# Scheduling and buffer changes in the second layer's seven-product MLP: form pools, early fetches, in-place combination and timing of the form splits

A Trainium2 kernel in Tile, reviewed for correctness before it was run.

## The reference

~~~python
import math
import jax, jax.numpy as jnp
from jax import lax
import numpy as np
D_MODEL = 1024
BATCH = 1
SEQ = 512
DEPTH = 2
DEC_BATCH = 1
DEC_SEQ = 512
PAST_LEN = 128
N_MIXERS = 2
N_RET_LAYERS = (DEPTH + 1) // 2
N_ATT_LAYERS = DEPTH // 2
GRID_W = 64
ROPE_THETA = 10000.0
EPS = 1e-6
RET_HEADS = 4
RET_DK = D_MODEL // RET_HEADS
RET_DV = 2 * D_MODEL // RET_HEADS
RET_CHUNK = 128
RET_IN = 2 * RET_HEADS * RET_DK + 2 * RET_HEADS * RET_DV
ATT_HD = 128
ATT_Q_HEADS = D_MODEL // ATT_HD
ATT_KV_HEADS = 2
ATT_GROUP = ATT_Q_HEADS // ATT_KV_HEADS
ATT_IN = (ATT_Q_HEADS + 2 * ATT_KV_HEADS) * ATT_HD
ATT_BLOCK = 128
D_FF = 4 * D_MODEL
kernel_name = 'hybrid_retention_gqa_adaln_encoder'
def rmsnorm(x, g):
    xf = x.astype(jnp.float32)
    y = xf * lax.rsqrt(jnp.mean(xf * xf, axis=-1, keepdims=True) + EPS)
    return (y * g.astype(jnp.float32)).astype(x.dtype)
def axial_rope_tables(n_tokens, head_dim):
    rows = n_tokens // GRID_W
    row = jnp.repeat(jnp.arange(rows, dtype=jnp.float32), GRID_W)
    col = jnp.tile(jnp.arange(GRID_W, dtype=jnp.float32), rows)
    nf = head_dim // 4
    inv = ROPE_THETA ** (-jnp.arange(nf, dtype=jnp.float32) / nf)
    ar = row[:, None] * inv[None, :]
    ac = col[:, None] * inv[None, :]
    return (jnp.cos(ar), jnp.sin(ar), jnp.cos(ac), jnp.sin(ac))
def _rot(seg, cos, sin):
    a, b = jnp.split(seg, 2, axis=-1)
    cos = cos[:, None, :]
    sin = sin[:, None, :]
    return jnp.concatenate([a * cos - b * sin, a * sin + b * cos], axis=-1)
def apply_axial_rope(x, tables):
    cos_r, sin_r, cos_c, sin_c = tables
    xf = x.astype(jnp.float32)
    half = xf.shape[-1] // 2
    return jnp.concatenate([_rot(xf[..., :half], cos_r, sin_r),
                            _rot(xf[..., half:], cos_c, sin_c)], axis=-1)
def adaln(c, w, b):
    mod = jax.nn.silu(c.astype(jnp.float32)) @ w.astype(jnp.float32) + b.astype(jnp.float32)
    return [m[:, None, :] for m in jnp.split(mod, 6, axis=-1)]
def retention(h, w_in, decay_logit, w_out, rope):
    b, n, _ = h.shape
    f32 = jnp.float32
    proj = h @ w_in
    q, k, v, g = jnp.split(proj, [RET_HEADS * RET_DK, 2 * RET_HEADS * RET_DK,
                                  2 * RET_HEADS * RET_DK + RET_HEADS * RET_DV], axis=-1)
    q = apply_axial_rope(q.reshape(b, n, RET_HEADS, RET_DK), rope) * (RET_DK ** -0.5)
    k = apply_axial_rope(k.reshape(b, n, RET_HEADS, RET_DK), rope)
    v = v.reshape(b, n, RET_HEADS, RET_DV).astype(f32)
    nc = n // RET_CHUNK
    def to_chunks(t):
        return t.reshape(b, nc, RET_CHUNK, RET_HEADS, t.shape[-1]).transpose(1, 0, 3, 2, 4)
    qc, kc, vc = to_chunks(q), to_chunks(k), to_chunks(v)
    log_g = -jax.nn.softplus(-decay_logit.astype(f32))
    lf, lb = log_g[0], log_g[1]
    idx = jnp.arange(RET_CHUNK, dtype=f32)
    diff = idx[:, None] - idx[None, :]
    d_fwd = jnp.where(diff >= 0, jnp.exp(lf[:, None, None] * jnp.maximum(diff, 0.0)), 0.0)
    d_bwd = jnp.where(diff < 0, jnp.exp(lb[:, None, None] * jnp.maximum(-diff, 0.0)), 0.0)
    scores = jnp.einsum('nbhjd,nbhld->nbhjl', qc, kc) * (d_fwd + d_bwd)
    inner = jnp.einsum('nbhjl,nbhle->nbhje', scores, vc)
    qdec_f = jnp.exp(lf[:, None] * (idx + 1.0))[:, :, None]
    kdec_f = jnp.exp(lf[:, None] * (RET_CHUNK - 1.0 - idx))[:, :, None]
    cdec_f = jnp.exp(lf * RET_CHUNK)[:, None, None]
    qdec_b = jnp.exp(lb[:, None] * (RET_CHUNK - idx))[:, :, None]
    kdec_b = jnp.exp(lb[:, None] * idx)[:, :, None]
    cdec_b = jnp.exp(lb * RET_CHUNK)[:, None, None]
    def fwd_step(state, xs):
        qi, ki, vi = xs
        out = jnp.einsum('bhjd,bhde->bhje', qi * qdec_f, state)
        state = state * cdec_f + jnp.einsum('bhld,bhle->bhde', ki * kdec_f, vi)
        return state, out
    def bwd_step(state, xs):
        qi, ki, vi = xs
        out = jnp.einsum('bhjd,bhde->bhje', qi * qdec_b, state)
        state = state * cdec_b + jnp.einsum('bhld,bhle->bhde', ki * kdec_b, vi)
        return state, out
    state0 = jnp.zeros((b, RET_HEADS, RET_DK, RET_DV), f32)
    _, cross_f = lax.scan(fwd_step, state0, (qc, kc, vc))
    _, cross_b = lax.scan(bwd_step, state0, (qc, kc, vc), reverse=True)
    y = (inner + cross_f + cross_b).transpose(1, 0, 3, 2, 4).reshape(b, n, RET_HEADS, RET_DV)
    mu = jnp.mean(y, axis=-1, keepdims=True)
    var = jnp.mean(jnp.square(y - mu), axis=-1, keepdims=True)
    y = (y - mu) * lax.rsqrt(var + EPS)
    y = y.reshape(b, n, RET_HEADS * RET_DV) * jax.nn.silu(g.astype(f32))
    return y.astype(h.dtype) @ w_out
def attention(h, w_in, q_gain, k_gain, w_out, rope):
    b, n, _ = h.shape
    proj = h @ w_in
    q, k, v = jnp.split(proj, [ATT_Q_HEADS * ATT_HD, (ATT_Q_HEADS + ATT_KV_HEADS) * ATT_HD], axis=-1)
    q = apply_axial_rope(rmsnorm(q.reshape(b, n, ATT_Q_HEADS, ATT_HD), q_gain), rope) * (ATT_HD ** -0.5)
    k = apply_axial_rope(rmsnorm(k.reshape(b, n, ATT_KV_HEADS, ATT_HD), k_gain), rope)
    v = v.reshape(b, n, ATT_KV_HEADS, ATT_HD)
    qb_all = q.reshape(b, n // ATT_BLOCK, ATT_BLOCK, ATT_KV_HEADS, ATT_GROUP, ATT_HD).swapaxes(0, 1)
    def block(qb):
        s = jnp.einsum('bqhgd,bkhd->bhgqk', qb, k)
        p = jax.nn.softmax(s.astype(jnp.float32), axis=-1)
        return jnp.einsum('bhgqk,bkhd->bqhgd', p.astype(v.dtype), v)
    o = lax.map(block, qb_all)
    o = o.swapaxes(0, 1).reshape(b, n, ATT_Q_HEADS * ATT_HD)
    return o.astype(h.dtype) @ w_out
def mlp(h, w1, w2):
    return jnp.square(jax.nn.relu(h @ w1)) @ w2
def trunk(x, c, mod_w, mod_b, norm1_g, norm2_g, ret_w_in, ret_decay, ret_w_out,
          att_w_in, att_q_gain, att_k_gain, att_w_out, mlp_w1, mlp_w2, final_g):
    n = x.shape[1]
    rope_ret = axial_rope_tables(n, RET_DK)
    rope_att = axial_rope_tables(n, ATT_HD)
    for i in range(DEPTH):
        sh1, sc1, g1, sh2, sc2, g2 = adaln(c, mod_w[i], mod_b[i])
        h = (rmsnorm(x, norm1_g[i]) * (1.0 + sc1) + sh1).astype(x.dtype)
        j = i // N_MIXERS
        if i % N_MIXERS == 0:
            m = retention(h, ret_w_in[j], ret_decay[j], ret_w_out[j], rope_ret)
        else:
            m = attention(h, att_w_in[j], att_q_gain[j], att_k_gain[j], att_w_out[j], rope_att)
        x = (x + g1 * m).astype(x.dtype)
        h = (rmsnorm(x, norm2_g[i]) * (1.0 + sc2) + sh2).astype(x.dtype)
        x = (x + g2 * mlp(h, mlp_w1[i], mlp_w2[i])).astype(x.dtype)
    return rmsnorm(x, final_g)
def setup_inputs(seed: int = 0) -> dict:
    key = jax.random.key(seed)
    ks = jax.random.split(key, 18)
    f32 = jnp.float32
    def nrm(k, shape, fan_in):
        return jax.random.normal(k, shape, f32) * (fan_in ** -0.5)
    gam_f = 1.0 - 2.0 ** (-5.0 - np.arange(RET_HEADS))
    gam = np.stack([gam_f, gam_f[::-1]])
    base = jnp.asarray(np.log(gam / (1.0 - gam)), f32)
    ret_decay = base[None] + 0.1 * jax.random.normal(ks[9], (N_RET_LAYERS, 2, RET_HEADS), f32)
    return {
        'x_prompt': jax.random.normal(ks[0], (BATCH, SEQ, D_MODEL), f32),
        'x_sample': jax.random.normal(ks[1], (DEC_BATCH, DEC_SEQ, D_MODEL), f32),
        'c_prompt': jax.random.normal(ks[2], (BATCH, D_MODEL), f32),
        'c_sample': jax.random.normal(ks[3], (DEC_BATCH, D_MODEL), f32),
        'mod_w': nrm(ks[4], (DEPTH, D_MODEL, 6 * D_MODEL), D_MODEL),
        'mod_b': 0.02 * jax.random.normal(ks[5], (DEPTH, 6 * D_MODEL), f32),
        'norm1_g': 1.0 + 0.05 * jax.random.normal(ks[6], (DEPTH, D_MODEL), f32),
        'norm2_g': 1.0 + 0.05 * jax.random.normal(ks[7], (DEPTH, D_MODEL), f32),
        'ret_w_in': nrm(ks[8], (N_RET_LAYERS, D_MODEL, RET_IN), D_MODEL),
        'ret_decay': ret_decay,
        'ret_w_out': nrm(ks[10], (N_RET_LAYERS, RET_HEADS * RET_DV, D_MODEL), RET_HEADS * RET_DV),
        'att_w_in': nrm(ks[11], (N_ATT_LAYERS, D_MODEL, ATT_IN), D_MODEL),
        'att_q_gain': 1.0 + 0.05 * jax.random.normal(ks[12], (N_ATT_LAYERS, ATT_HD), f32),
        'att_k_gain': 1.0 + 0.05 * jax.random.normal(ks[13], (N_ATT_LAYERS, ATT_HD), f32),
        'att_w_out': nrm(ks[14], (N_ATT_LAYERS, ATT_Q_HEADS * ATT_HD, D_MODEL), ATT_Q_HEADS * ATT_HD),
        'mlp_w1': nrm(ks[15], (DEPTH, D_MODEL, D_FF), D_MODEL),
        'mlp_w2': nrm(ks[16], (DEPTH, D_FF, D_MODEL), D_FF),
        'final_g': 1.0 + 0.05 * jax.random.normal(ks[17], (D_MODEL,), f32),
    }
def reference(x_prompt, x_sample, c_prompt, c_sample, mod_w, mod_b, norm1_g, norm2_g,
              ret_w_in, ret_decay, ret_w_out, att_w_in, att_q_gain, att_k_gain, att_w_out,
              mlp_w1, mlp_w2, final_g):
    y_prompt = trunk(x_prompt, c_prompt, mod_w, mod_b, norm1_g, norm2_g, ret_w_in, ret_decay,
                     ret_w_out, att_w_in, att_q_gain, att_k_gain, att_w_out, mlp_w1, mlp_w2, final_g)
    y_sample = trunk(x_sample, c_sample, mod_w, mod_b, norm1_g, norm2_g, ret_w_in, ret_decay,
                     ret_w_out, att_w_in, att_q_gain, att_k_gain, att_w_out, mlp_w1, mlp_w2, final_g)
    return (y_prompt, y_sample)
_drawn_inputs = setup_inputs
def setup_inputs(seed=0):
    import zlib
    import numpy as np
    out = dict(_drawn_inputs(seed))
    spreads = {}
    factors = {'att_q_gain': 8.0, 'att_k_gain': 8.0}
    for name, (base, spread) in spreads.items():
        noise = np.random.default_rng([zlib.crc32(name.encode()), seed]).standard_normal(out[name].shape)
        drawn = base * np.exp(spread * noise) if base else spread * noise
        out[name] = __import__('jax').numpy.asarray(drawn.astype(out[name].dtype))
    for name, factor in factors.items():
        out[name] = (out[name] * factor).astype(out[name].dtype)
    return out
~~~

## The kernel before

This version passed the check below.

Parts that the change does not touch are left out, as marked.

~~~python
from contextlib import ExitStack, contextmanager
import concourse.bass as bass
import concourse.tile as tile
from concourse import mybir
from concourse._compat import with_exitstack
F32 = mybir.dt.float32
F32R = mybir.dt.float32r
BF16 = mybir.dt.bfloat16
I32 = mybir.dt.int32
AF = mybir.ActivationFunctionType
ALU = mybir.AluOpType
AX = mybir.AxisListType
P = 128
T = 512
KD = 8
EPS = 1e-6
POOL_MLP0 = (2, 4, 6)
POOL_ATT = (2, 4, 6)
POOL_MLP1 = (5, 7)
ORDER_FIRST = "q0 q1 z0 q2 z1 z2 q3 z3"
ORDER = "g1 g2 g3 q0 z0 q1 z1 q2 z2 z3 q3"
PACE = 0.55
SQ_W = 10
SQ_RAW = 3
SQ_SUM = 4
SQ_F = 12
HEADS_FIRST = 30
@with_exitstack
def kernel_body(
    ctx: ExitStack,
    tc: tile.TileContext,
    xs,
    cs,
    modw,
    modb,
    n1g,
    n2g,
    fg,
    wq0,
    wri,
    rdec,
    wro,
    wai,
    qgain,
    kgain,
    wao,
    w1,
    w2,
    ident_d,
    rope_r,
    rope_a,
    posneg,
    outs,
):
    nc = tc.nc
    act = nc.scalar.activation
    tt = nc.vector.tensor_tensor
    ts = nc.vector.tensor_scalar
    stt = nc.vector.scalar_tensor_tensor
    mm = nc.tensor.matmul
    strict = [True]
    def ld(dst, src):
        ins = nc.sync.dma_start(dst, src)
        if strict[0]:
            tc.keep_in_program_order(ins)
        ld.last = ins
    const = ctx.enter_context(tc.tile_pool(name="const", bufs=1))
    rp = ctx.enter_context(tc.tile_pool(name="rp", bufs=48))
    fp = ctx.enter_context(tc.tile_pool(name="fp", bufs=12))
    pp = ctx.enter_context(tc.tile_pool(name="pp", bufs=8))
    sm = ctx.enter_context(tc.tile_pool(name="sm", bufs=6))
    line = sm.tile([P, 16], F32, name="line", bufs=1)
    nc.vector.memset(line, 0.0)
    mixer = ExitStack()
    xfp = mixer.enter_context(tc.tile_pool(name="xfp", bufs=3))
    wp = mixer.enter_context(tc.tile_pool(name="wp", bufs=4))
    rawp = mixer.enter_context(tc.tile_pool(name="rawp", bufs=2))
    dp = mixer.enter_context(tc.tile_pool(name="dp", bufs=1))
    psa = ctx.enter_context(tc.tile_pool(name="psa", bufs=4, space=bass.MemoryType.PSUM))
    dram = ctx.enter_context(tc.tile_pool(name="dram", bufs=1, space=bass.MemoryType.DRAM))
    def rtile():
        return rp.tile([P, T], F32R, tag="r", name="r")
    def sftile():
        return rp.tile([P, T], F32, tag="r", name="rs")
    def ftile():
        return fp.tile([P, T], F32, tag="f", name="f")
    def r2tile():
        return r2p.tile([P, T], F32R, tag="r2", name="r2")
    def f2tile():
        return f2p.tile([P, T], F32, tag="f2", name="f2")
    ps = {}
    @contextmanager
    def banks_of(**tags):
        with ExitStack() as st:
            for t, n in tags.items():
                ps[t] = st.enter_context(tc.tile_pool(name="ps" + t, bufs=n, space=bass.MemoryType.PSUM))
            yield
            for t in tags:
                del ps[t]
    def bank(t):
        return ps[t].tile([P, T], F32, tag=t, name="p" + t)
    def mbank():
        return bank("m") if "m" in ps else abank()
    def ptile():
        return pp.tile([P, T], F32, tag="p", name="p")
    def xtile():
        return xfp.tile([P, T], F32, tag="x", name="xf")
    def abank():
        return psa.tile([P, T], F32, tag="a", name="pa")
    def small(w):
        return sm.tile([P, w], F32, tag=f"s{w}", name=f"s{w}")
    dec = const.tile([P, 8], F32)
    lg = const.tile([P, 8], F32)
    nc.scalar.dma_start(dec, rdec.to_broadcast([P, 8]))
    ident = const.tile([P, P], F32)
    ones = const.tile([P, P], F32)
    nc.vector.memset(ones, 1.0)
    mhalf = const.tile([P, 16], F32)
    nc.vector.memset(mhalf, -0.5)
    mb_sb = const.tile([P, 96], F32)
    gn_sb = const.tile([P, 5, KD], F32)
    bg, loaded = [], []
    pace = [0.0, 0.0]
    def bg_dot():
        if loaded:
            f, hv = loaded.pop()
            f(hv)
    def bg_load():
        if bg:
            f, g = bg.pop(0)
            loaded.append((g, f()))
    def tick(ins):
# ... lines 133 to 138 left out
    def flush():
        while bg or loaded:
            bg_dot()
            bg_load()
    sq = {}
    def rawtile():
        return sq["p"].tile([P, 1024], F32, tag="raw", name="rawq", bufs=SQ_RAW)
    def wtile():
        return sq["p"].tile([P, T], F32R, tag="w", name="wh", bufs=SQ_W)
    def sumtile():
        return sq["s"].tile([P, T], F32, tag="sum", name="sum")
    def sqtile():
        return sq["f"].tile([P, T], F32R, tag="sf", name="sf")
# ... lines 152 to 155 left out
    def piece(src, alloc=None):
        if sq:
            raw = rawtile()
            ld(raw, src)
            return [split(raw[:, t * T:(t + 1) * T], alloc or wtile) for t in range(2)]
        hi, lo, ins = load_piece(src)
        tick(ins)
        return hi, lo
    def load_piece(src):
        raw = rawp.tile([P, 1024], F32, tag="raw", name="raw")
        ld(raw, src)
        hi = wp.tile([P, 1024], F32R, tag="whi", name="whi")
        lo = wp.tile([P, 1024], F32R, tag="wlo", name="wlo")
# ... lines 169 to 171 left out
    def piece2(src, pages):
# ... lines 173 to 175 left out
        raw = rawp.tile([P, 1024], F32, tag="raw", name="raw")
        ld(raw, src)
        return [split(raw[:, t * T:(t + 1) * T]) for t in range(2)]
    def mm3(ps, a, b, first, last):
        mm(ps, a[0], b[0], start=first, stop=False)
        mm(ps, a[0], b[1], start=False, stop=False)
        return mm(ps, a[1], b[0], start=False, stop=last)
    def split(src_f32, alloc=None):
        alloc = alloc or rtile
        hi, lo = alloc(), alloc()
        split.last = act(hi, src_f32, AF.Copy)
        split.dve = tt(lo, src_f32, hi.bitcast(F32), ALU.subtract)
        return hi, lo
    def rsqrt_small(v, w, pool=False):
        y = small(w)
        if pool:
# ... lines 192 to 202 left out
        return y
    def fetch(src, alloc=xtile, eng=nc.gpsimd):
        t = alloc()
        eng.dma_start(t, src)
        return t
    class Stats:
        def __init__(self):
            self.acc, self.n = None, 0
        def add(self, x):
            if self.acc is None:
                self.acc = ftile()
                act(self.acc, x, AF.Square)
            else:
                sq = ftile()
                act(sq, x, AF.Square)
                tt(self.acc, self.acc, sq, ALU.add)
        def diag(self, st=None, pool=False):
            if st is None:
                st = mbank()
                for b in range(4):
                    mm(st[:, b:b + 1], self.acc[:, b * P:(b + 1) * P], ones[:, 0:1], start=True, stop=True)
            v = small(4)
            ts(v, st[:, 0:4], 1.0 / 1024, EPS, ALU.mult, ALU.add)
# ... lines 226 to 230 left out
            return dg
        def spread(self, dg, sb=False):
            bc = mbank()
            mm(bc, ones, dg, start=True, stop=True)
            if not sb:
                return bc
# ... lines 237 to 239 left out
    def modulate(x, s, b, bc):
        u = ftile()
        stt(u, x, s, bc, ALU.mult, ALU.mult)
        hi, lo = rtile(), rtile()
        act(hi, u, AF.Identity, bias=b)
        modulate.last = stt(lo, u, b, hi.bitcast(F32), ALU.add, ALU.subtract)
        return hi, lo
    def modulate_pool(x, s, b, bc):
        u, full, hi, lo = ftile(), ftile(), rtile(), rtile()
        nc.gpsimd.tensor_tensor(u, x, bc, ALU.mult)
        act(hi, u, AF.Identity, bias=b, scale=s)
# ... lines 251 to 258 left out
    def modulate_keep(x, s, b, bc, dst):
        u, full, hi, lo = ftile(), ftile(), rtile(), rtile()
        stt(u, x, s, bc, ALU.mult, ALU.mult)
        act(hi, u, AF.Identity, bias=b)
# ... lines 263 to 266 left out
    class Norm:
        def __init__(self, st, tiles, s, b, sb=False, pool=(), keep=None):
            self.pool, self.keep = pool, keep
            self.st, self.tiles, self.s, self.b, self.sb, self.h = st, tiles, s, b, sb, []
# ... lines 271 to 274 left out
        def m(self, n=KD):
            for k in range(len(self.h), min(KD, len(self.h) + n)):
                a = (self.tiles(k), self.s[:, k:k + 1], self.b[:, k:k + 1], self.bc)
                if self.keep is not None:
                    self.h.append(modulate_keep(*a, self.keep[k]))
                    continue
                f = modulate_pool if k in self.pool else modulate
                self.h.append(f(*a))
        def steps(self, per=2):
# ... lines 284 to 318 left out
    def dot(a, w, cb, k):
        for hf in range(2):
            junk = sm.tile([P, T], BF16, tag="junk", name="junk", bufs=1)
# ... lines 322 to 332 left out
    def new_col(layer, ch, s):
        modc[layer, ch, s] = const.tile([P, KD], F32, name=f"mc{layer}_{ch}_{s}")
    def mod_chunk(cb, layer, ch, seqs=(0, 1), alt=False):
        accs = {s: small(2 * KD) for s in seqs}
        for s in seqs:
# ... lines 338 to 372 left out
    def decay_strip(h, alloc=None):
        get = ld if alloc else nc.gpsimd.dma_start
        alloc = alloc or ftile
        d = dp.tile([P, 896], F32, tag="d", name="dstrip")
# ... lines 377 to 504 left out
    class Mlp:
# ... lines 506 to 529 left out
        def downs_stream(self, g, s, buf, st):
            g2 = modc[self.L, 5, s]
            for i in range(4):
                w = self.w2(g, i)
                for t in range(2):
                    o = 2 * i + t
                    xo = fetch(buf[o])
                    ps = mbank()
                    for k in range(4):
# ... lines 539 to 544 left out
        def group(self, g):
# ... lines 546 to 550 left out
            for i in range(4):
                w = self.w2(g, i)
                for s in range(2):
                    self.down(w, i, s)
        def ups(self, g, s, fs):
            if fs[0] == 0:
                self.hh[s] = []
# ... lines 558 to 563 left out
    def product(ps, w, form, first):
        n = len(form)
        for k in range(n):
            a, b = wk(w, k), form[k]
            more = dict(skip_group_check=not first)
            mm(ps, a[0], b[0], start=first and k == 0, stop=False, **more)
            mm(ps, a[0], b[1], start=False, stop=False, **more)
            mm(ps, a[1], b[0], start=False, stop=k == n - 1, **more)
    def seven(load1, load2, form, done):
        r1, r2 = rawtile(), rawtile()
# ... lines 574 to 576 left out
        A = abank()
        w = split(a11, wtile)
        product(A, w, form(1), True)
        done(1, A)
        yield
        w = split(a12, wtile)
        B = mbank()
        product(B, w, form(2), True)
        done(2, B)
        yield
        p5, p6, p3, p7 = sumtile(), sumtile(), sumtile(), sumtile()
        tt(p5, a21, a22, ALU.add)
        tt(p6, p5, a11, ALU.add)
        w = split(p6, wtile)
        product(A, w, form(6), False)
        done(6, A)
        tt(p7, a11, a21, ALU.add)
        tt(p3, p6, a12, ALU.add)
        yield
        w = split(p5, wtile)
        Y = mbank()
        product(Y, w, form(5), True)
        done(5, Y)
        yield
        w = split(p7, wtile)
        product(A, w, form(7), False)
        done(7, A)
        yield
        w = split(a22, wtile)
        product(A, w, form(4), False)
        done(4, A)
        yield
        w = split(p3, wtile)
        product(Y, w, form(3), False)
        done(3, Y)
    def in_turn(units, after):
        units = list(units)
        def go(n, *js):
            for j in js:
                if 0 <= n < len(units):
                    run(units[n], 1)
                    after(n, j)
        for n in range(len(units) + 1):
            go(n, 1, 2)
            go(n - 1, 4)
            go(n, 6)
            go(n - 1, 3)
            go(n, 5, 7)
    def combine(b11, b12, b21, b22, get, eng=None):
        t1, t2, t3, t4 = get(), get(), get(), get()
        tt(t1, b11, b12, ALU.subtract)
        stt(t2, t1, -1.0, b22, ALU.mult, ALU.subtract)
        tt(t3, b22, b12, ALU.subtract)
        stt(t4, t2, -1.0, b21, ALU.mult, ALU.subtract)
        return {5: t1, 6: t2, 7: t3, 4: t4}
    class Wide:
        def __init__(self, m, hpark, hhpark, place):
            self.m, self.hpark, self.hhpark, self.place = m, hpark, hhpark, place
        def h_forms(self, k):
            m = self.m
            if k == 0:
                self.f = {i: [] for i in (1, 2, 3, 4, 5, 6, 7)}
            b = [fetch(self.hpark[s][kt], ftile) for kt in (k, k + 4) for s in range(2)]
            for i, t in combine(*b, ftile).items():
                self.f[i].append(split(t, self.place(i, k)))
            self.f[1].append(m.h[0][k])
            self.f[2].append(m.h[0][k + 4])
            self.f[3].append(m.h[1][k + 4])
        def up(self, f0, f1, n, whole):
            m, out = self.m, self.hhpark[n]
            u = {}
            def put(i, t):
                nc.gpsimd.dma_start(out[i - 1], t)
            def done(i, ps):
                if i == 1:
                    u[1] = ftile()
                    act(u[1], ps, AF.Copy)
                elif i == 2:
                    tt(u[1], ps, u[1], ALU.add)
                    b = ptile()
                    act(u[1], u[1], AF.Relu)
                    act(b, u[1], AF.Square)
                    u[11] = b
                    put(1, b)
                elif i == 6:
                    u[2] = ftile()
                    act(u[2], ps, AF.Copy)
                elif i == 5:
                    u[5] = ps
                elif i == 7:
                    c = ftile()
                    act(c, ps, AF.Copy)
                    tt(c, u[5], c, ALU.add)
                    b = ptile()
                    stt(b, c, 0.0, c, ALU.min, ALU.mult)
                    u[22] = b
                    put(3, b)
                elif i == 4:
                    r, b = ftile(), ptile()
                    act(r, ps, AF.Relu, scale=-1.0)
                    act(b, r, AF.Square)
                    u[21] = b
                    put(2, b)
                else:
                    tt(u[2], ps, u[2], ALU.add)
                    b = ptile()
                    stt(b, u[2], 0.0, u[2], ALU.max, ALU.mult)
                    if not whole:
                        put(4, b)
                        return
                    for i, t in combine(u[11], b, u[21], u[22], ftile).items():
                        put(i, t)
            L = m.L
            return seven(lambda t: ld(t, w1[L, f0]), lambda t: ld(t, w1[L, f1]),
                         lambda i: self.f[i], done)
        def fetch_form(self, src, j):
            tiles = []
            for k in range(4):
                hi, lo = self.place(j, k)(), self.place(j, k)()
                nc.gpsimd.dma_start(lo.bitcast(F32), src(k))
                tiles.append((hi, lo))
            def cut():
                for hi, lo in tiles:
                    raw = lo.bitcast(F32)
                    act(hi, raw, AF.Copy)
                    tt(lo, raw, hi.bitcast(F32), ALU.subtract)
            return tiles, cut
        def down(self, c, g, i):
            m = self.m
            L = m.L
            def form(j):
                return self.forms[c][j]
            def add(ps, s, t, neg):
                o = 2 * i + t
                x, gate = m.x[s][o], (self.neg if neg else lambda s: modc[L, 5, s])(s)
                stt(x, ps, gate[:, o:o + 1], x, ALU.mult, ALU.add)
            def done(j, ps):
                if j in (1, 2):
                    add(ps, 0, 0, False)
                elif j in (6, 3):
                    add(ps, 1, 0, False)
                elif j in (7, 5):
                    add(ps, 1, 1, True)
                else:
                    add(ps, 0, 1, True)
            def load(t):
                return lambda r: ld(r.rearrange("p (g c) -> p g c", g=2),
                                    w2[L, g:g + 2, i][:, :, t * T:(t + 1) * T].rearrange("g p c -> p g c"))
            return seven(load(0), load(1), form, done)
        def neg(self, s):
            return self.ng[s]
        def negate(self):
            self.ng = []
            for s in range(2):
                t = const.tile([P, KD], F32, name=f"ng{self.m.L}_{s}")
                ts(t, modc[self.m.L, 5, s], -1.0, None, ALU.mult)
                self.ng.append(t)
    def wide_mlp(wide, m):
        pairs = [(8 * c + k + 4, 8 * c + k + 8) for c in range(3) for k in range(4)] + [(28, 29), (30, 31)]
        units = [wide.up(f0, f1, n, n < 12) for n, (f0, f1) in enumerate(pairs)]
        first = len(units)
        units += [wide.down(c, 1 + 2 * c, i) for c in range(3) for i in range(4)]
        wide.forms = [{}, {}, {}]
        late = []
        m.x, m.hh = [[], []], [[], []]
        def fetch_x(i):
            for s, alloc in ((0, ftile), (1, ptile)):
                m.x[s] += [fetch(park[s][2 * i + t], alloc) for t in range(2)]
        def after(n, j):
            if late:
                late[0][0] -= 1
                if late[0][0] <= 0:
                    late.pop(0)[1]()
            if n == first - 1 and j == 6:
                fetch_x(0)
            if n == first and j == 5:
                fetch_x(1)
            if first < n < first + 3 and j == 1:
                fetch_x(n - first + 1)
            c, i = divmod(n - first + 1, 4)
            if i or not 0 <= c < 4:
                return
            if c < 3:
                wide.forms[c][j], cut = wide.fetch_form(lambda k: hhpark[4 * c + k][j - 1], j)
            elif j < 3:
                s = j - 1
                m.hh[s], cut = wide.fetch_form(
                    lambda k: hhpark[12 + k // 2][(0, 3, 1, 2)[2 * (k % 2) + s]], 1)
            else:
                return
            late.append([2, cut])
        in_turn(units, after)
        while late:
            late.pop(0)[1]()
    def attn_tables():
        ct, st_ = ftile(), ftile()
        nc.scalar.dma_start(ct, rope_a[0])
        nc.scalar.dma_start(st_, rope_a[1])
        tabs = []
        for i, gain in enumerate((qgain, kgain)):
            gb = sm.tile([P, P], F32, tag="gb", name="gb", bufs=1)
            nc.scalar.dma_start(gb, gain.to_broadcast([P, P]))
            if i == 0:
                c2, s2 = ftile(), ftile()
            else:
                c2, s2 = ct, st_
            v4 = lambda t: t.rearrange("p (j d) -> p j d", d=P)
            tt(v4(c2), v4(ct), gb.unsqueeze(1).to_broadcast([P, 4, P]), ALU.mult)
            for lo in (0, 64):
                hi = 64 - lo
                tt(v4(s2)[:, :, lo:lo + 64], v4(st_)[:, :, lo:lo + 64],
                   gb[:, hi:hi + 64].unsqueeze(1).to_broadcast([P, 4, 64]), ALU.mult)
            tabs.append((c2, s2))
        return tabs
    class Att:
        def __init__(self, s, h, tabs):
            self.s, self.h, self.tabs = s, h, tabs
            self.qT, self.pend, self.o, self.rq = {}, {}, [], {}
        def proj(self, c):
            banks = [abank() for _ in range(4)]
            for i in range(4):
                w = piece(wai[c, i])
                for t in range(2):
                    k = 2 * i + t
                    wv = (w[0][:, t * T:(t + 1) * T], w[1][:, t * T:(t + 1) * T])
                    for j in range(4):
                        hj = tuple(z[:, j * P:(j + 1) * P] for z in self.h[k])
                        mm3(banks[j], hj, wv, k == 0, k == KD - 1)
                if i < 3:
                    yield
            nh = 2 if c == 2 else 4
            nw = nh * P
            n = 4 * nh
# ... lines 810 to 815 left out
            for j in range(4):
                sq = ftile()
                for i in range(nh):
                    act(sq[:, i * P:(i + 1) * P], raw[j][:, i * P:(i + 1) * P], AF.Square,
                        accum_out=ssq[:, j * nh + i:j * nh + i + 1])
            v = small(n)
            ts(v, ssq, 1.0 / P, EPS, ALU.mult, ALU.add)
            r = rsqrt_small(v, n)
            ct, st_ = self.tabs[1 if c == 2 else 0]
            q3 = lambda t: t[:, 0:nw].rearrange("p (h d) -> p h d", d=P)
            if c == 2:
                self.v = []
                for jj in range(2):
                    hi, lo = rtile(), rtile()
                    for t in range(2):
                        src = raw[2 * jj + t][:, 256:512]
# ... lines 832 to 835 left out
            else:
                rq = const.tile([P, n], F32, name=f"rq{self.s}_{c}")
# ... lines 838 to 841 left out
            for j in range(4):
                if j == 2:
                    yield
                qn, t1 = raw[j], ftile()
                if c == 2:
                    rb = r[:, j * nh:(j + 1) * nh].unsqueeze(2).to_broadcast([P, nh, P])
                    tt(q3(qn), q3(qn), rb, ALU.mult)
                cj = ct[:, j * P:(j + 1) * P].unsqueeze(1).to_broadcast([P, nh, P])
                tt(q3(t1), q3(qn), cj, ALU.mult)
                t2 = ftile()
                for lo in (0, 64):
                    hi = 64 - lo
                    sj = st_[:, j * P + lo:j * P + lo + 64].unsqueeze(1).to_broadcast([P, nh, 64])
                    tt(q3(t2)[:, :, lo:lo + 64], q3(qn)[:, :, hi:hi + 64], sj, ALU.mult)
                tt(t1[:, 0:nw], t1[:, 0:nw], t2[:, 0:nw], ALU.add)
                qr.append(t1)
            yield
            for hd in range(nh):
# ... lines 860 to 865 left out
        def soft(self, n):
            qT = self.qT.pop((n // 4, n % 4))
            kT = self.qT[(2, n // 4)]
            ps_ = []
            for j in range(4):
                ps = bank("s")
                mm3(ps, tuple(z[:, j * P:(j + 1) * P] for z in qT), kT, True, True)
                rq = self.rq[n // 4][:, 4 * j + n % 4:4 * j + n % 4 + 1]
                mx = small(1)
# ... lines 875 to 881 left out
                if j % 4:
                    act(p, p, AF.Copy, scale=rc)
                else:
                    ts(p, p, rc, None, ALU.mult)
                ps_.append(p)
            self.pend[n] = ps_
        def pv(self, n):
            p = self.pend.pop(n)
            vc = (n // 4) * P
            pT = []
# ... lines 892 to 913 left out
        def out(self, src, dst, st):
            g1 = modc[1, 2, self.s]
            for o in range(KD):
                w = piece(wao[o])
                xo = fetch(src[o])
                ps = mbank()
                for k in range(KD):
# ... lines 921 to 926 left out
    def run(g, n=None):
        while n is None or n > 0:
            try:
                next(g)
# ... lines 931 to 939 left out
    hpark = [dram.tile([KD, P, T], F32, name=f"hpark{i}") for i in range(2)]
    hhpark = [dram.tile([7, P, T], F32, name=f"hhpark{i}") for i in range(14)]
    park = [dram.tile([KD, P, T], F32, name=f"park{i}") for i in range(4)]
    f2_ctx = tc.tile_pool(name="f2p", bufs=8)
# ... lines 944 to 960 left out
    def mods_dots(k):
        for ch in (1, 0):
            dot(ma[ch], mw.pop((k, ch)), cb[0], k)
        for ch in (1, 0):
            mod_cols(ma[ch], 0, ch, 0, k, k + 1)
    st0 = stats_of(x0)
    mods_load(0)
    mods_dots(0)
    dg = st0.diag(pool=True)
    wq = piece2(wq0[0], False)
    mods_load(1)
    bc = st0.spread(dg)
# ... lines 973 to 1018 left out
    first_ld = ld.last
    strict[0] = False
    r.vv = [split(b) for b in banks_v]
    g0 = r.g_mm(0, 0, abank)
# ... lines 1023 to 1029 left out
    with tc.issue_after(split.dve.ins), tc.issue_after(first_ld.ins):
        cb[1] = cond(1)
    mod_chunk(cb, 0, 2, (0,), True)
    pace[0] = 1.0
    mlps = [Mlp(0), Mlp(1)]
    m = mlps[0]
    for step in range(8):
        s, n = divmod(step, 4)
        nm = None
        r.scores(n, strip)
        if step == 3:
            with tc.issue_after(first_pool.ins):
                s1 = stats_of(fetch(xs[1][k]) for k in range(KD))
            nm = Norm(s1, lambda k: fetch(xs[1][k]),
                      modc[0, 1, 1], modc[0, 0, 1], True)
            r1 = Ret(1, None, nm.h)
        if step == 7:
            nm = Norm(stats_of(fetch(park[0][k]) for k in range(KD)), lambda k: fetch(park[0][k]),
                      modc[0, 4, 0], modc[0, 3, 0], True)
            m.h[0] = nm.h
        if step > 0:
            r.v(n)
        if nm is not None:
            nm.a()
        r.g(n, [0] if step else [3])
        if nm is not None:
            nm.c()
        r.y(n)
        if nm is not None:
            nm.m()
        if step < 7:
            strip = decay_strip((n + 1) % 4)
        if step == 7:
            r.g(n, [1, 2, 3])
        if step < 7:
            nxt = r1 if step == 3 else r
            n1 = (n + 1) % 4
            for t in (ORDER if step else ORDER_FIRST).split():
                i = int(t[1])
                if t[0] == "q":
                    nxt.qk(n1, i)
                elif t[0] == "z":
                    r.tz([i])
                else:
                    r.g(n, [i])
            if step == 0:
# ... lines 1076 to 1085 left out
            if step == 3:
                while len(bg) > 23 or (loaded and len(bg) == 24):
                    bg_dot()
                    bg_load()
            if step == 6:
                flush()
            if step == 3:
                r.out(n, lambda o: nc.gpsimd.dma_start(park[0][o], x0[o]))
                r1.x = [fetch(xs[1][k], ptile) for k in range(KD)]
                r = r1
            else:
                r.out(n)
        else:
            m.x[1] = r.x
            m.ups(0, 0, [0])
            r.tz([0, 1])
            m.ups(0, 0, [1])
            r.tz([2, 3])
            m.ups(0, 0, [2])
            st1 = Stats()
            r.out(n, lambda o: st1.add(r.x[o]))
            with tc.issue_after(r.last.ins):
                m.x[0] = [fetch(park[0][k], ftile, nc.scalar) for k in range(KD)]
            nm = Norm(st1, lambda k: m.x[1][k], modc[0, 4, 1], modc[0, 3, 1], True, POOL_MLP0)
            m.h[1] = nm.h
            m.ups(0, 0, [3])
            nm.a()
            d = m.downs(0, 0)
            run(d, 1)
            nm.c()
            nm.m()
            run(d)
            m.ups(0, 1, [0, 1, 2, 3])
            run(m.downs(0, 1))
    for ch in (1, 0, 2, 3, 4, 5):
# ... lines 1121 to 1124 left out
    flush()
    m.ups(6, 0, [0, 1, 2, 3])
    run(m.downs(6, 0))
    f2_ctx.__exit__(None, None, None)
    r2p = mixer.enter_context(tc.tile_pool(name="r2p", bufs=8))
    st = [Stats(), Stats()]
    def parker(s):
# ... lines 1132 to 1134 left out
        return after
    m.ups(7, 0, [0, 1, 2, 3])
    run(m.downs(7, 0, parker(0)))
    nm = Norm(st[0], lambda k: m.x[0][k], modc[1, 1, 0], modc[1, 0, 0], True, POOL_ATT)
    m.ups(6, 1, [0])
    nm.a()
    m.ups(6, 1, [1])
    nm.c()
    m.ups(6, 1, [2, 3])
    nm.m()
    run(m.downs(6, 1, lambda o: nc.gpsimd.dma_start(park[1][o], m.x[1][o])))
    psm_ctx.__exit__(None, None, None)
    pst_ctx = banks_of(s=2, t=2)
    pst_ctx.__enter__()
    tabs = attn_tables()
    a0 = Att(0, nm.h, tabs)
    nm1 = Norm(st[1], lambda k: fetch(park[1][k]), modc[1, 1, 1], modc[1, 0, 1], True)
    a1 = Att(1, nm1.h, tabs)
    p2, p0, p1 = a0.proj(2), a0.proj(0), a0.proj(1)
# ... lines 1154 to 1170 left out
    def fill():
        for i in range(4):
            m.ups(7, 1, [i])
            yield
            run(p1, 1)
        yield from m.downs_stream(7, 1, park[1], st[1])
        yield from p1
        yield from nm1.steps(4)
        yield from part(q2, 4)
        yield from zipped(q2, q0)
    f = fill()
    weave(a0.heads(), f)
    run(f)
    m = mlps[1]
    st = [Stats(), Stats()]
    with tc.issue_after(a0.last.ins):
        run(q0)
    o0 = a0.out(park[0], park[2], st[0])
    run(q1, 4)
    run(o0, 1)
    run(q1, 1)
    run(o0, 1)
    run(q1)
    nm = Norm(st[0], lambda k: fetch(park[2][k]), modc[1, 4, 0], modc[1, 3, 0], True, keep=hpark[0])
    m.h[0] = nm.h
    def fill():
        yield from o0
        yield from nm.steps(4)
        for f in range(4):
            m.ups(0, 0, [f])
            yield
    f = fill()
    weave(a1.heads(), f)
    run(f)
    run(a1.out(park[1], park[3], st[1]))
    with tc.issue_after(a1.last.ins):
        m.x[0] = [fetch(park[2][k], ftile) for k in range(KD)]
        m.x[1] = [fetch(park[3][k], ptile) for k in range(KD)]
    pst_ctx.__exit__(None, None, None)
    psm_ctx = banks_of(m=4)
    psm_ctx.__enter__()
    mixer.close()
    sq["s"] = ctx.enter_context(tc.tile_pool(name="su", bufs=SQ_SUM, reuse_waits="tile"))
    sq["f"] = ctx.enter_context(tc.tile_pool(name="sf", bufs=SQ_F, reuse_waits="tile"))
    sq["p"] = ctx.enter_context(tc.tile_pool(name="sq", bufs=1, reuse_waits="tile"))
    nm = Norm(st[1], lambda k: m.x[1][k], modc[1, 4, 1], modc[1, 3, 1], True, keep=hpark[1])
    m.h[1] = nm.h
    wide = Wide(m, hpark, hhpark, lambda i, k: sqtile if i == 6 or (i == 5 and k < 2) else rtile)
    wide.negate()
    d = m.downs(0, 0, lambda o: nc.gpsimd.dma_start(park[0][o], m.x[0][o]))
    run(d, 1)
    nm.a()
    run(d, 1)
    nm.c()
    nm.m()
    run(d)
    m.ups(0, 1, [0, 1])
    wide.h_forms(0)
    m.ups(0, 1, [2, 3])
    wide.h_forms(1)
    d = m.downs(0, 1, lambda o: nc.gpsimd.dma_start(park[1][o], m.x[1][o]))
    run(d, 1)
    wide.h_forms(2)
    run(d, 1)
    wide.h_forms(3)
    run(d)
    wide_mlp(wide, m)
    def finish(s, st):
        dg = st.diag()
        yield
        bc = st.spread(dg)
        for k in range(KD):
            stt(m.x[s][k], m.x[s][k], gn_sb[:, 4, k:k + 1], bc, ALU.mult, ALU.mult)
            nc.scalar.dma_start(outs[s][k], m.x[s][k])
    st = [Stats(), Stats()]
    run(m.downs(7, 0, lambda o: st[0].add(m.x[0][o])))
    f = finish(0, st[0])
    ws = [m.w2(7, i, rtile) for i in range(4)]
    lead = [f]
    x, g2 = m.x[1], modc[1, 5, 1]
    def last_downs(b0, b1, prev=None):
        hs, nb = slice(b0 * P, b1 * P), b1 - b0
        H = nb * P
        acc = ftile()
        vs = [mbank() for _ in range(nb)]
        for o in range(KD):
            w, t = ws[o // 2], o % 2
            ps = abank()
            for k in range(4):
                mm3(ps[:, 0:H], wk(w, t * 4 + k), tuple(z[:, hs] for z in m.hh[1][k]), k == 0, k == 3)
            stt(x[o][:, hs], ps[:, 0:H], g2[:, o:o + 1], x[o][:, hs], ALU.mult, ALU.add)
            sq = ftile() if o else acc
            act(sq[:, 0:H], x[o][:, hs], AF.Square)
            if 0 < o < KD - 1:
                tt(acc[:, 0:H], acc[:, 0:H], sq[:, 0:H], ALU.add)
            if o == KD - 2 or o == KD - 1:
                src = acc if o == KD - 2 else sq
                for b in range(nb):
                    mm(vs[b][:, 0:1], src[:, b * P:(b + 1) * P], ones[:, 0:1],
                       start=o == KD - 2, stop=o == KD - 1)
            if prev and o >= 2:
                run(prev, 1)
            if lead and o in (2, 4):
                run(lead[0], 1)
        if prev:
            run(prev)
        v = small(nb)
        for b in range(nb):
            ts(v[:, b:b + 1], vs[b][:, 0:1], 1.0 / 1024, EPS, ALU.mult, ALU.add)
        y = rsqrt_small(v, nb, True)
        dg = ftile()
        tt(dg[:, 0:H].rearrange("p (b d) -> p b d", d=P), ident.unsqueeze(1).to_broadcast([P, nb, P]),
           y.unsqueeze(2).to_broadcast([P, nb, P]), ALU.mult)
        return hs, dg
    def last_out(hs, dg):
        bc = mbank()
        H = hs.stop - hs.start
        mm(bc[:, 0:H], ones, dg[:, 0:H], start=True, stop=True)
        for k in range(KD):
            if k % 2 == 0:
# ... lines 1291 to 1293 left out
    a = last_downs(0, 2)
    run(lead.pop())
    b = last_downs(2, 4, last_out(*a))
    run(last_out(*b))
    psm_ctx.__exit__(None, None, None)
def _rope_consts():
    import numpy as np
    row = np.repeat(np.arange(8, dtype=np.float32), 64)
    col = np.tile(np.arange(64, dtype=np.float32), 8)
# ... lines 1303 to 1314 left out
def _layout(inp):
    import numpy as np
    A = {k: np.asarray(v) for k, v in inp.items()}
# ... lines 1318 to 1338 left out
    wa = A["att_w_in"][0]
    wa = np.concatenate([wa[:, i * 128:(i + 1) * 128][:, pa] if i < 10 else wa[:, i * 128:(i + 1) * 128]
                         for i in range(12)], axis=1)
    rope_r, rope_a, posneg = _rope_consts()
    cols = lambda g: g.reshape(-1, 128).T
    return {
        "xs": np.stack([A["x_prompt"][0].T.reshape(8, 128, 512), A["x_sample"][0].T.reshape(8, 128, 512)]),
# ... lines 1346 to 1366 left out
def kernel(**inputs):
# ... lines 1368 to 1371 left out
    from concourse.bass_utils import run_bass_kernel_spmd as _run
    nc = _bacc.Bacc("TRN2", target_bir_lowering=False, num_devices=1)
    arrays, args = {}, []
    for name, a in _layout(inputs).items():
        a = _np.ascontiguousarray(a)
        arrays[f"in_{name}_dram"] = a
        args.append(nc.dram_tensor(f"in_{name}_dram", a.shape, _mybir.dt.from_np(a.dtype), kind="ExternalInput").ap())
    out = nc.dram_tensor("out_0_dram", (2, 8, 128, 512), F32, kind="ExternalOutput").ap()
# ... lines 1380 to 1386 left out
~~~

## The change

The change smooths the entry into the seven-product MLP. It fetches the parked activations one or two steps ahead of `h_forms` and combines them partly in place, so that 12 `f` slots are enough. It trades two `w` buffers for three more `sf` buffers, so that another form-5 tile pair leaves the crowded `r` pool, and it reorders and aligns the pools. It also splits one Norm's modulation around a down step, and it gives each refetched form's DMA one more step to land before its split is issued.

~~~diff
--- before.py
+++ after.py
@@ -19,12 +19,12 @@
 POOL_MLP1 = (5, 7)
 ORDER_FIRST = "q0 q1 z0 q2 z1 z2 q3 z3"
 ORDER = "g1 g2 g3 q0 z0 q1 z1 q2 z2 z3 q3"
 PACE = 0.55
-SQ_W = 10
+SQ_W = 8
 SQ_RAW = 3
 SQ_SUM = 4
-SQ_F = 12
+SQ_F = 15
 HEADS_FIRST = 30
 @with_exitstack
 def kernel_body(
     ctx: ExitStack,
@@ -68,9 +68,9 @@
     rp = ctx.enter_context(tc.tile_pool(name="rp", bufs=48))
     fp = ctx.enter_context(tc.tile_pool(name="fp", bufs=12))
     pp = ctx.enter_context(tc.tile_pool(name="pp", bufs=8))
     sm = ctx.enter_context(tc.tile_pool(name="sm", bufs=6))
-    line = sm.tile([P, 16], F32, name="line", bufs=1)
+    line = sm.tile([P, 48], F32, name="line", bufs=1)
     nc.vector.memset(line, 0.0)
     mixer = ExitStack()
     xfp = mixer.enter_context(tc.tile_pool(name="xfp", bufs=3))
     wp = mixer.enter_context(tc.tile_pool(name="wp", bufs=4))
@@ -621,24 +621,26 @@
             go(n - 1, 4)
             go(n, 6)
             go(n - 1, 3)
             go(n, 5, 7)
-    def combine(b11, b12, b21, b22, get, eng=None):
-        t1, t2, t3, t4 = get(), get(), get(), get()
+    def combine(b11, b12, b21, b22, get, over=False):
+        t1, t2 = get(), get()
+        t3, t4 = (b12, b21) if over else (get(), get())
         tt(t1, b11, b12, ALU.subtract)
         stt(t2, t1, -1.0, b22, ALU.mult, ALU.subtract)
         tt(t3, b22, b12, ALU.subtract)
         stt(t4, t2, -1.0, b21, ALU.mult, ALU.subtract)
         return {5: t1, 6: t2, 7: t3, 4: t4}
     class Wide:
         def __init__(self, m, hpark, hhpark, place):
-            self.m, self.hpark, self.hhpark, self.place = m, hpark, hhpark, place
+            self.m, self.hpark, self.hhpark, self.place, self.b = m, hpark, hhpark, place, []
+        def h_fetch(self, k):
+            self.b.append([fetch(self.hpark[s][kt], ftile) for kt in (k, k + 4) for s in range(2)])
         def h_forms(self, k):
             m = self.m
             if k == 0:
                 self.f = {i: [] for i in (1, 2, 3, 4, 5, 6, 7)}
-            b = [fetch(self.hpark[s][kt], ftile) for kt in (k, k + 4) for s in range(2)]
-            for i, t in combine(*b, ftile).items():
+            for i, t in combine(*self.b.pop(0), ftile, True).items():
                 self.f[i].append(split(t, self.place(i, k)))
             self.f[1].append(m.h[0][k])
             self.f[2].append(m.h[0][k + 4])
             self.f[3].append(m.h[1][k + 4])
@@ -763,9 +765,9 @@
                 m.hh[s], cut = wide.fetch_form(
                     lambda k: hhpark[12 + k // 2][(0, 3, 1, 2)[2 * (k % 2) + s]], 1)
             else:
                 return
-            late.append([2, cut])
+            late.append([3, cut])
         in_turn(units, after)
         while late:
             late.pop(0)[1]()
     def attn_tables():
@@ -1209,28 +1211,36 @@
     pst_ctx.__exit__(None, None, None)
     psm_ctx = banks_of(m=4)
     psm_ctx.__enter__()
     mixer.close()
+    sq["f"] = ctx.enter_context(tc.tile_pool(name="sf", bufs=SQ_F, reuse_waits="tile"))
     sq["s"] = ctx.enter_context(tc.tile_pool(name="su", bufs=SQ_SUM, reuse_waits="tile"))
-    sq["f"] = ctx.enter_context(tc.tile_pool(name="sf", bufs=SQ_F, reuse_waits="tile"))
     sq["p"] = ctx.enter_context(tc.tile_pool(name="sq", bufs=1, reuse_waits="tile"))
     nm = Norm(st[1], lambda k: m.x[1][k], modc[1, 4, 1], modc[1, 3, 1], True, keep=hpark[1])
     m.h[1] = nm.h
-    wide = Wide(m, hpark, hhpark, lambda i, k: sqtile if i == 6 or (i == 5 and k < 2) else rtile)
+    wide = Wide(m, hpark, hhpark, lambda i, k: sqtile if i == 6 or (i == 5 and k < 3) else rtile)
     wide.negate()
     d = m.downs(0, 0, lambda o: nc.gpsimd.dma_start(park[0][o], m.x[0][o]))
     run(d, 1)
     nm.a()
     run(d, 1)
     nm.c()
+    nm.m(4)
+    run(d, 1)
     nm.m()
     run(d)
-    m.ups(0, 1, [0, 1])
+    wide.h_fetch(0)
+    m.ups(0, 1, [0])
+    wide.h_fetch(1)
+    m.ups(0, 1, [1])
     wide.h_forms(0)
-    m.ups(0, 1, [2, 3])
+    m.ups(0, 1, [2])
+    wide.h_fetch(2)
+    m.ups(0, 1, [3])
     wide.h_forms(1)
     d = m.downs(0, 1, lambda o: nc.gpsimd.dma_start(park[1][o], m.x[1][o]))
     run(d, 1)
+    wide.h_fetch(3)
     wide.h_forms(2)
     run(d, 1)
     wide.h_forms(3)
     run(d)
~~~

## The check

The check is the build for the chip, then a run in the instruction-level simulator with its race detector on. The run must end, and the outputs must be finite and agree with the reference within bounds. The ways it can end:

A. it passes
B. a data race: two accesses to the same memory (SBUF, PSUM or DRAM) that nothing orders, a PSUM bank conflict among them
C. a semaphore race: a wait that different increments can meet, or an increment or clear that is not ordered with a wait and can change what the wait sees
D. deadlock or hang: instructions wait on each other for ever, whether the build finds the cycle, the simulator stops, or the run times out
E. NaN or inf turns up in an output or on the way
F. wrong values: finite, but they differ from the reference by more than the check allows
G. a read of memory that was never written or still holds another tile's data, or an access out of bounds
H. the build refuses the kernel: no space, an operand or instruction that the hardware rules do not allow, or a check of the builder such as low-precision accumulation
I. the chip stops the program with an error

## The review, before the run

**Space.** `sf` 15×2 KiB, `su` 4×2, raw 3×4 and `w` 8×2 come to 66 KiB. The mixer's visible pools come to 65.5 KiB (6+32+8+3.5+16). With `rp`+`fp`+`pp` at 136 KiB, and about 208 KiB usable by the Trainium skill's SBUF page, about 6 KiB is left for `const` and `sm`. The visible tiles there sum to roughly 5.6 KiB. This is tight but plausible. `sf`+`su` end at 38 KiB, exactly where `wp` ended.

**`combine(..., over=True)`.** `t1` has read `b12` before `t3` overwrites it, and `t4` is the last reader of `b21`. Safe. The other caller keeps four fresh tiles.

**`h_fetch`/`h_forms`.** Fetches 0,1 come before forms 0, fetch 2 before forms 1, and fetch 3 before forms 2 and 3. `pop(0)` matches them. At most 4+4+2 = 10 of 12 `f` slots are held by these. `nm.m()` has issued all `hpark` writes earlier.

**`r` slots.** At `h_forms(3)`: 16 (`h[0]`) + 8 (`h[1]` upper) + 18 forms + 8 `hh[1]` = 50 against 48. The old count was 52, and it passed because the downs need only `w` tiles. Safe.

**`w` = 8.** A piece takes 4 and a `seven` step takes 2, each freed by the next product. Safe. `sf` needs 8+6 = 14 of 15.

**`nm.m(4)` then `nm.m()`.** `m` resumes at `len(self.h)`. Safe.

**`late.append([3, cut])`.** `fetch_form` only DMAs raw data into `lo`. `hi` is first written inside `cut`, so `cut` must be issued before any product that uses the form. `after` decrements only `late[0][0]`, once per call and after that step's product, so cuts drain at one per three calls when queued.

Take L = `first - 1` = 13, with `in_turn` order 1, 2, (n-1) 4, 6, (n-1) 3, 5, 7:

- t1 (13,1): append form 1.
- t2 (13,2): head 2, append form 2.
- t3 (12,4): head 1.
- t4 (13,6): cut 1, append form 6.
- t5 (12,3): form 2 at 2.
- t6 (13,5): form 2 at 1, append form 5.
- t7 (13,7): cut 2, append form 7.
- t8 (14,1), t9 (14,2): form 6 at 2, then 1.
- t10 (13,4): cut 6, append form 4. This is just in time for (14,6).
- t11 (14,6): form 5 at 2.
- t12 (13,3): form 5 at 1, append form 3.
- t13 (14,5): `run(units[n], 1)` issues the product with `forms[0][5]` first. Only then does `after` run cut 5.

So `product(Y, w, form(5), True)` of the first down unit reads four `hi` tiles that no earlier instruction wrote, and `lo` tiles that still hold the whole raw value. Form 7 follows: it is used before t14 and cut at t16. Forms 4 and 3 are late too.

With the old count of 2 the cuts fell at t3, t5, t7, t9, t11, t13 and t15, all ahead of uses at t8, t9, t11, t13, t14, t17 and t19.

Automatic dependencies cannot repair this. The matmul precedes the write in program order, so the framework sees a write after a read, not a producer. The `hi` slots are either unassigned or recycled bytes of earlier `sf`/`r` tiles, and the simulator refuses such a read. Less likely outcomes are a scheduler stall, because the slot comes with a write that waits for the read, or a builder check.

The place that deserves least trust is the count in `late`.

A 5%, B 2%, C 1%, D 13%, E 6%, F 4%, G 59%, H 9%, I 1%.
Forecast: G.

## The result

The version read memory that it had not written, or went out of bounds.

~~~text
RuntimeError: Attempt to read data for sbuf tensor sf_19827 (id: 3888) accessed memory that's potentially conflicting with
  - sf_17365 (line 151, id: 3380)
~~~

## The repair

A later version passed the same check. Against the failing version:

~~~diff
--- before.py
+++ after.py
@@ -739,22 +739,22 @@
         first = len(units)
         units += [wide.down(c, 1 + 2 * c, i) for c in range(3) for i in range(4)]
         wide.forms = [{}, {}, {}]
         late = []
         m.x, m.hh = [[], []], [[], []]
         def fetch_x(i):
             for s, alloc in ((0, ftile), (1, ptile)):
                 m.x[s] += [fetch(park[s][2 * i + t], alloc) for t in range(2)]
         def after(n, j):
-            if late:
-                late[0][0] -= 1
-                if late[0][0] <= 0:
-                    late.pop(0)[1]()
+            for e in late:
+                e[0] -= 1
+            if late and late[0][0] <= 0:
+                late.pop(0)[1]()
             if n == first - 1 and j == 6:
                 fetch_x(0)
             if n == first and j == 5:
                 fetch_x(1)
             if first < n < first + 3 and j == 1:
                 fetch_x(n - first + 1)
             c, i = divmod(n - first + 1, 4)
             if i or not 0 <= c < 4:
                 return
~~~

## Why

**The fault.** `fetch_form` only starts DMAs into the `lo` tiles. The `hi` tiles are first written inside `cut`, by `act(hi, raw, AF.Copy)`. A product that uses a form must therefore come after that form's `cut` in the code.

The change raised the delay from `late.append([2, cut])` to `late.append([3, cut])`. The countdown in `after` stayed `late[0][0] -= 1`, which counts down only the head of the list. An entry behind the head does not age, so a full queue drains one cut per three calls instead of one per two. Entries arrive faster than that, and the lag grows.

**The count.** `in_turn` calls `after(n, j)` after each product. The first refetch begins at n = `first - 1` = 13. The calls from there run as follows.

| Call | Unit, product | Cut run | Form appended |
|---|---|---|---|
| 1 | (13,1) | | 1 |
| 2 | (13,2) | | 2 |
| 3 | (12,4) | | |
| 4 | (13,6) | 1 | 6 |
| 5 | (12,3) | | |
| 6 | (13,5) | | 5 |
| 7 | (13,7) | 2 | 7 |
| 8 | (14,1) | | |
| 9 | (14,2) | | |
| 10 | (13,4) | 6 | 4 |
| 11 | (14,6) | | |
| 12 | (13,3) | | 3 |
| 13 | (14,5) | 5, after the product | |

At call 13, `run(units[n], 1)` issues `product(Y, w, form(5), True)` before `after` runs cut 5. Unit 14 is the first down unit. The first matmul of that product reads `b[0]`, the `hi` of form 5, k = 0, which no earlier instruction wrote.

**The message.** `place` now gives `sqtile` for `i == 6 or (i == 5 and k < 3)`, so that `hi` is an `sf` tile. Form 6 is cut at call 10 and used at call 11, which leaves form 5 as the `sf` form that is late. The tool reports a read of `sf_19827` in memory that conflicts with `sf_17365`. That tile comes from line 151, the return of `sqtile`, so it is an earlier `sf` tile whose bytes are still there. Forms 7, 4 and 3 would be late as well, but the run stops before them.

With the old count of 2, the cuts fell at calls 3, 5, 7, 9, 11, 13 and 15. The uses are at 8, 9, 11, 13, 14, 17 and 19, so the head-only countdown did no harm there.

**The repair.** `for e in late: e[0] -= 1` ages every entry on each call. Each cut then runs three calls after its own append: forms 1, 2, 6, 5, 7, 4 and 3 at calls 4, 5, 7, 9, 10, 13 and 15. All of them precede their uses. The line `if late and late[0][0] <= 0` still pops at most one per call. That suffices, because entries are appended on different calls and so expire on different calls.

This is a cure: the write of `hi` now stands before the read in the code. No check was relaxed. The printed repair leaves the count of 3, the pool sizes and order, the in-place `combine`, the `h_fetch` calls and the `line` width as they were, and that version passed. None of those is at fault on its own.

**Not settled.** The message names neither the unit nor the form. Form 5 of unit 14 comes from the count. Which earlier form owned `sf_17365` is not shown. Going back to a count of 2 should also pass here, but with the other changes in place that was not run.

## On a chip

Yes. By the code, the matmuls would take stale bytes of an earlier tile as `hi` and the whole raw value as `lo`, so the down products and the output would be wrong, with nothing in the kernel to notice it. This rests on the code and the tool message; no chip run is shown.

## The review in hindsight

The review named the cause and the letter. The deciding step was to separate what `fetch_form` issues from what `cut` issues: "`hi` is first written inside `cut`, so `cut` must be issued before any product that uses the form." It then noticed that "`after` decrements only `late[0][0]`" and wrote out the call order of `in_turn` against the countdown, up to "(14,5): `run(units[n], 1)` issues the product with `forms[0][5]` first."

Redoing the same count with the old value of 2 showed why the earlier version was sound, which isolated the changed number. The remark that the slots could be "recycled bytes of earlier `sf`/`r` tiles" matches the tool's message. The places it closed as safe or plausible (space, the in-place combine, the `f`, `r` and `w` slots, `nm.m(4)`) all stayed unchanged in the version that passed. No real flaw in it shows.

## What to carry to other kernels

When a delay on deferred work is lengthened, check whether every queued entry ages or only the head. With a head-only countdown the number is a drain interval, and a queue that fills faster falls further behind with each entry. Write out the call order and place each deferred write against its first reader, paying attention to whether the hook runs before or after the consumer of that same step. Automatic dependency tracking follows the order of the code, so it does not turn a later write into the producer of an earlier read.
